# A change to a kernel

A Trainium2 kernel in raw Bass. Each change is traced through the code before it is run; then its result is given, and at the end why.

## The inputs

From the reference program:

~~~python
D_MODEL = 1024
BATCH = 1
SEQ = 512
DEPTH = 1
MIX_WIDTH = D_MODEL
MOBA_HEADS = 4
MOBA_WIDTH = MIX_WIDTH // 4
MOBA_DH = MOBA_WIDTH // MOBA_HEADS
MOBA_BLOCK = 256
MOBA_TOPK = 3
MOBA_Q_CHUNK = 16
MLSTM_HEADS = 4
MLSTM_WIDTH = MIX_WIDTH // 2
MLSTM_DV = MLSTM_WIDTH // MLSTM_HEADS
MLSTM_DQK = MLSTM_DV // 2
MLSTM_CHUNK = 64
MLSTM_CONV = 4
NSA_HEADS = 4
NSA_WIDTH = MIX_WIDTH - MOBA_WIDTH - MLSTM_WIDTH
NSA_DH = NSA_WIDTH // NSA_HEADS
NSA_CMP_LEN = 32
NSA_CMP_STRIDE = 16
NSA_CMP_HIDDEN = 256
NSA_SEL_BLOCK = 64
NSA_TOPN = 8
NSA_WINDOW = 512
NSA_Q_CHUNK = 64
D_FF = 4 * D_MODEL
NORM_EPS = 1e-6
NEG_INF = -1e30
IN_SPLITS = (
    MOBA_WIDTH, MOBA_WIDTH, MOBA_WIDTH,
    MLSTM_HEADS * MLSTM_DQK, MLSTM_HEADS * MLSTM_DQK,
    MLSTM_WIDTH, MLSTM_WIDTH,
    MLSTM_HEADS, MLSTM_HEADS,
    NSA_WIDTH,
    NSA_DH, NSA_DH, NSA_DH, NSA_DH, NSA_DH, NSA_DH,
    3 * NSA_HEADS,
)
D_IN = sum(IN_SPLITS)
kernel_name = 'hybrid_moba_mlstm_nsa_trunk'
def setup_inputs(seed: int = 0) -> dict:
    key = jax.random.key(seed)
    ks = jax.random.split(key, 14)
    f32 = jnp.float32
    def normal(k, shape, scale):
        return jax.random.normal(k, shape, f32) * scale
    qk_width = 2 * MLSTM_HEADS * MLSTM_DQK
    i_bias = normal(ks[5], (DEPTH, MLSTM_HEADS), 0.1)
    f_bias = jnp.linspace(3.0, 6.0, MLSTM_HEADS, dtype=f32)[None, :] + normal(ks[6], (DEPTH, MLSTM_HEADS), 0.1)
    return {
        'x': normal(ks[0], (BATCH, SEQ, D_MODEL), 1.0),
        'norm_g': 1.0 + normal(ks[1], (DEPTH, 4, D_MODEL), 0.02),
        'w_in': normal(ks[2], (DEPTH, D_MODEL, D_IN), D_MODEL ** -0.5),
        'mlstm_conv_w': normal(ks[3], (DEPTH, MLSTM_CONV, qk_width), MLSTM_CONV ** -0.5),
        'mlstm_conv_b': normal(ks[4], (DEPTH, qk_width), 0.02),
        'mlstm_gate_b': jnp.stack([i_bias, f_bias], axis=1),
        'nsa_cmp_pe': normal(ks[7], (DEPTH, 2, NSA_CMP_LEN, NSA_DH), 0.02),
        'nsa_cmp_w1': normal(ks[8], (DEPTH, 2, NSA_CMP_LEN * NSA_DH, NSA_CMP_HIDDEN), (NSA_CMP_LEN * NSA_DH) ** -0.5),
        'nsa_cmp_w2': normal(ks[9], (DEPTH, 2, NSA_CMP_HIDDEN, NSA_DH), NSA_CMP_HIDDEN ** -0.5),
        'head_g': 1.0 + normal(ks[10], (DEPTH, MIX_WIDTH), 0.02),
        'w_out': normal(ks[11], (DEPTH, MIX_WIDTH, D_MODEL), MIX_WIDTH ** -0.5),
        'w_mlp1': normal(ks[12], (DEPTH, D_MODEL, D_FF), D_MODEL ** -0.5),
        'w_mlp2': normal(ks[13], (DEPTH, D_FF, D_MODEL), D_FF ** -0.5),
    }
def setup_inputs(seed=0):
    import zlib
    import numpy as np
    out = dict(_drawn_inputs(seed))
    spreads = {}
    factors = {'mlstm_conv_b': 7.032, 'nsa_cmp_pe': 5.116, 'head_g': 3.844}
    for name, (base, spread) in spreads.items():
        noise = np.random.default_rng([zlib.crc32(name.encode()), seed]).standard_normal(out[name].shape)
        drawn = base * np.exp(spread * noise) if base else spread * noise
        out[name] = jnp.asarray(drawn.astype(out[name].dtype))
    for name, factor in factors.items():
        out[name] = (out[name] * factor).astype(out[name].dtype)
    return out
~~~

## The kernel

This version passes the check below. Parts that the changes do not touch are left out, as marked.

~~~python
from contextlib import ExitStack
import concourse.bass as bass
from concourse import mybir
ALU = mybir.AluOpType
ACT = mybir.ActivationFunctionType
AX = mybir.AxisListType
F32 = mybir.dt.float32
F32R = mybir.dt.float32r
BF16 = mybir.dt.bfloat16
I32 = mybir.dt.int32
P = 128
SEQ = 512
D = 1024
NT = SEQ // P
NC = D // P
DH = 64
DV = 128
HEADS = 4
# ... lines 19 to 23 left out
NP_ = NCMP + 1
# ... lines 25 to 29 left out
C_B, C_LQ, C_LK, C_LO, C_KVS, C_NQ, C_LV, C_MQ, C_MK, C_CMP, C_WO, C_MLP = 0, 2, 3, 4, 6, 7, 8, 10, 11, 12, 16, 20
# ... lines 31 to 34 left out
J_B, J_CONV, J_LO, J_LI, J_LF, J_KV, J_KS, J_NQ, J_GC, J_LV, J_MQ, J_MK, J_MB, J_H = (
# ... lines 36 to 38 left out
READER = "vvvv" "vvvv" "aaaa" "v" "v" "v" "a" "aa" "a" "vvvv" "aa" "vv" "aaaa" "vv"
K_ORDER = [2, 3, 4, 5, 6, 7, 0, 1]
PAIRS = [("sel", 0), ("sel", 1), ("win", 0), ("win", 1), ("moba", 0), ("moba", 1)]
SHARED = (0, 1, C_CMP + 3, C_MLP)
N_NSA = 4
NU = NT * len(PAIRS)
ML_UNITS = [(p, i) for p in range(2) for i in range(NT)]
S_BANK = [0, 1, 2, 3, 7]
# ... lines 47 to 53 stand in the diff
    return c % 3 if c < C_WO + 3 else [1, 2, 0, 3][(c - C_WO) % 4]
def ring_previous(c):
    return c - 3 if c < C_WO + 3 else c - 4
def build(nc, x, norm_g, w_in, conv_w, conv_b, gate_b, cmp_pe, cmp_w1, cmp_w2, head_g, w_out, w1, w2, out):
    ctx = ExitStack()
    with ctx:
        base = (nc.sbuf_base + 63) // 64 * 64
# ... lines 61 to 82 left out
        ident = put("ident", [P, P], F32)
# ... lines 84 to 91 left out
        w2k = put("w2k", [P, 2, 2, DH], F32)
        w2v = put("w2v", [P, 2, DH], F32)
# ... lines 94 to 99 left out
        gt = put("gt", [P, NT, 12], F32)
# ... lines 101 to 116 left out
        mqT = at("mqT", [P, 2, SEQ], F32, o_m)
        mkT = at("mkT", [P, 2, SEQ], F32, o_m + 4096)
        nqT = at("nqT", [P, 2, SEQ], F32, o_m + 8192)
        gain_b = at("gain_b", [P, D], F32, o_m + 8192)
        mq_lo, mk_lo = at("mq_lo", [P, 2, SEQ], F32R, o_m), at("mk_lo", [P, 2, SEQ], F32R, o_m + 4096)
# ... lines 122 to 127 left out
        mq_st = at("mq_st", [P, HEADS, SEQ], F32R, o_m + 22848)
# ... lines 129 to 140 left out
        mk_st = [at("mk_st0", [P, 2, SEQ], F32R, o_m + 8192), at("mk_st1", [P, 2, SEQ], F32R, o_r)]
        junk_w = at("junk_w", [P, D], F32, o_m)
        cexp = at("cexp", [P, NT, 4, NP_], F32, o_r)
        cexpT = at("cexpT", [P, NT, P], F32, o_r + 2048)
        vbd = at("vbd", [P, HEADS * DH], F32, o_r + 4096)
# ... lines 146 to 152 left out
        ps = ctx.enter_context(nc.psum_tensor("ps", [P, 8, 512], F32))
# ... lines 154 to 157 left out
        def half_rows(m):
            return slice(DH * m, DH * m + DH)
# ... lines 160 to 174 left out
        mq_hi, mq_lo_ready, mk_hi, mk_lo_ready = (sem(n) for n in ("mq_hi", "mq_lo_ready", "mk_hi", "mk_lo_ready"))
        nq_in, mk_in, mq_in = sem("nq_in"), [sem("mk_in0"), sem("mk_in1")], [sem("mq_in0"), sem("mq_in1")]
# ... lines 177 to 179 left out
        hi_done, lo_done = sem("hi_done"), sem("lo_done")
# ... lines 181 to 188 left out
        read_v, read_a = sem("read_v"), sem("read_a")
# ... lines 190 to 201 left out
        cs_done, cs_sub, cs_exp, cs_ready = sem("cs_done"), sem("cs_sub"), sem("cs_exp"), sem("cs_ready")
        ct_done, ct_ready, co_done, co_used = sem("ct_done"), sem("ct_ready"), sem("co_done"), sem("co_used")
        ml_s, ml_p, ml_o, ml_used, ml_ss = sem("ml_s"), sem("ml_p"), sem("ml_o"), sem("ml_used"), sem("ml_ss")
        ml_rn, nsa_rn, ml_y, nsa_y, moba_y = (sem(n) for n in ("ml_rn", "nsa_rn", "ml_y", "nsa_y", "moba_y"))
# ... lines 206 to 217 left out
        def reads(n):
            return (read_v if READER[n] == "v" else read_a), READER[:n + 1].count(READER[n])
        def released(c):
            inside = [C_B, C_LO, C_LV, C_CMP, C_CMP + 1, C_CMP + 2, C_WO, C_WO + 1]
            if c in inside:
                return part_used, inside.index(c) + 1
            if c < C_WO:
                return job_done, {C_B + 1: J_B + 4, C_LQ: J_CONV + 2, C_LK: J_CONV + 4, C_LO + 1: J_LO + 4,
                                  C_KVS: J_KS + 1, C_NQ: J_NQ + 2, C_LV + 1: J_LV + 4, C_MQ: J_MQ + 2,
                                  C_MK: J_MK + 2, C_CMP + 3: J_H + 1}[c]
            if c < C_MLP:
                return wo_done, {C_WO + 2: 7, C_WO + 3: 8}[c]
            b, k = divmod(c - C_MLP, PER_BLOCK)
            if k < FB // 2:
                return up_done, FB * b + 2 * (k + 1)
            half, q = divmod(k - FB // 2, 2)
# ... lines 234 to 236 left out
        def chunk_parts(c):
# ... lines 238 to 251 left out
            if c < C_WO:
                l0 = 8 * (c - C_CMP)
                return 256, [((0, 256), cmp_w1[0, j, l0 * DH:(l0 + 8) * DH, :].rearrange("(l d) h -> d l h", d=DH))
                             for j in range(2)]
            if c < C_MLP:
                kset, half = divmod(c - C_WO, 2)
# ... lines 258 to 261 left out
            b, k = divmod(c - C_MLP, PER_BLOCK)
# ... lines 263 to 265 left out
            half, q = divmod(k - FB // 2, 2)
# ... lines 267 to 277 left out
        def _(sp):
            def load_chunk(c):
                if c >= RAW:
                    sp.wait_ge(lo_done, c - RAW + 1)
                    if c - RAW in SHARED:
                        sp.wait_ge(lo_first, SHARED.index(c - RAW) + 1)
# ... lines 284 to 286 left out
                for j, ((n0, n), src) in enumerate(parts):
                    if C_CMP <= c < C_WO:
                        dst = view[DH * j:DH * j + DH, :, :]
                    elif C_WO <= c < C_MLP:
# ... lines 291 to 295 left out
                    sp.dma_start(dst, src).then_inc(raw_in[c % RAW], 16)
            def load_x(t):
                sp.dma_start(xres[:, t, :], x[0, t * P:(t + 1) * P, :]).then_inc(x_in[t], 16)
            load_x(0)
            sp.dma_start(gain_a[:], norm_g[0, 0:1, :].to_broadcast([P, D])).then_inc(gain0_in, 16)
# ... lines 301 to 305 left out
            sp.dma_start(rows[0:16, :], conv_w[0].rearrange("k (c p) -> (k c) p", p=P)).then_inc(small_in, 16)
            sp.dma_start(rows[16:20, :], conv_b[0].rearrange("(c p) -> c p", p=P)).then_inc(small_in, 16)
            sp.dma_start(rows[20:28, :], head_g[0].rearrange("(c p) -> c p", p=P)).then_inc(small_in, 16)
            sp.dma_start(pe_rows[:].rearrange("l (j d) -> l j d", j=2), cmp_pe[0].rearrange("j l d -> l j d")).then_inc(small_in, 16)
            with nc.allow_non_contiguous_dma(reason="eight gate biases"):
                sp.dma_start(gb[:], gate_b[0].rearrange("j h -> h j")).then_inc(small_in, 16)
            load_chunk(2)
            for s in range(2):
                sp.dma_start(w2k[:, :, s, :], cmp_w2[0, 0].rearrange("(t p) d -> p t d", p=P)).then_inc(small_in, 16)
            sp.dma_start(w2v[:], cmp_w2[0, 1].rearrange("(t p) d -> p t d", p=P)).then_inc(small_in, 16)
            for c in range(3, NCHUNK):
                if c == C_WO:
                    sp.wait_ge(hn_ready, NT)
                    sp.dma_start(gain_a[:], norm_g[0, 1:2, :].to_broadcast([P, D])).then_inc(gain1_in, 16)
                    for h in range(HEADS):
                        p, m = divmod(h, 2)
                        sp.wait_ge(nq_lo_ready, h + 1)
                        sp.dma_start(nq_st[half_rows(1 - m), h, :].bitcast(F32), nq_lo[half_rows(m), p, :].bitcast(F32)).then_inc(nq_in, 16)
                if c == C_MLP:
                    for h in range(HEADS):
                        p, m = divmod(h, 2)
                        sp.wait_ge(mk_hi, h + 1)
                        sp.dma_start(mk_st[p][half_rows(1 - m), m, :].bitcast(F32), mk_st[p][half_rows(m), m, :].bitcast(F32)).then_inc(mk_in[p], 16)
                    for h in range(HEADS):
                        p, m = divmod(h, 2)
                        sp.wait_ge(mq_lo_ready, h + 1)
                        sp.dma_start(mq_st[half_rows(1 - m), h, :].bitcast(F32), mq_lo[half_rows(m), p, :].bitcast(F32)).then_inc(mq_in[p], 16)
                if c == C_MLP + 1:
                    sp.wait_ge(s_done, 2 * NU)
                    sp.dma_start(gain_b[:], norm_g[0, 2:3, :].to_broadcast([P, D])).then_inc(gain2_in, 16)
                if c == C_MLP + PER_BLOCK:
                    sp.wait_ge(x1_ready, 2 * NT)
                    sp.dma_start(gain_a[:], norm_g[0, 3:4, :].to_broadcast([P, D])).then_inc(gain3_in, 16)
                load_chunk(c)
            for t in range(NT):
                for k, half in enumerate((1, 0)):
                    sp.wait_ge(res_ready, 2 * t + k + 1)
                    h0 = 512 * half
                    sp.dma_start(out[0, t * P:(t + 1) * P, h0:h0 + 512], xres[:, t, h0:h0 + 512]).then_inc(stored, 16)
            sp.wait_ge(stored, 16 * 2 * NT)
# ... lines 346 to 348 left out
        def _(pool):
            nc.gpsimd.memset(ident[:], 0.0).then_inc(consts, 1)
            pool.wait_ge(consts, 1)
            nc.gpsimd.affine_select(out=ident[:], in_=ident[:], compare_op=ALU.not_equal, fill=1.0, base=0,
# ... lines 353 to 372 left out
            def low_half(c):
# ... lines 374 to 376 left out
                nc.gpsimd.tensor_tensor(ring_l[r][:, n0:n], raw[c % RAW][:, n0:n], ring_h[r][:, n0:n].bitcast(F32),
                                        ALU.subtract).then_inc(lo_done, 1)
            for c in range(C_WO):
                low_half(c)
            for h in range(HEADS):
                pool.wait_ge(w_exp, h + 1)
                for i in range(NT):
                    last = nc.gpsimd.affine_select(out=block_of(W[:, h // 2], h % 2, i, i), in_=block_of(W[:, h // 2], h % 2, i, i), compare_op=ALU.is_ge,
                                                   fill=0.0, base=0, pattern=[[1, P]], channel_multiplier=-1)
# ... lines 386 to 397 stand in the diff
            rn = stat[:, R_NSA:R_NSA + 16].rearrange("p (t h o) -> p t h o", h=HEADS, o=1).to_broadcast([P, NT, HEADS, DH])
            yn = y[:, :, 768:1024].rearrange("p t (h d) -> p t h d", h=HEADS)
            nc.gpsimd.tensor_tensor(yn, yn, rn, ALU.mult).then_inc(nsa_y, 1)
            for c in range(C_MLP, NCHUNK):
                low_half(c)
            pool.wait_ge(gain3_in, 16)
            for t in range(NT):
# ... lines 405 to 407 left out
        def _(act):
            def high_half(c):
                act.wait_ge(raw_in[c % RAW], raw_full(c))
                if c == C_WO + 3:
# ... lines 412 to 415 left out
                nc.scalar.activation(ring_h[r][:, 0:n], raw[c % RAW][:, 0:n], ACT.Copy).then_inc(hi_done, 1)
# ... lines 417 to 427 left out
            def x_high(t):
                act.wait_ge(xt_done, t + 1)
                for b in range(2):
                    nc.scalar.activation(xT_h[:, 4 * b:4 * b + 4, t * P:(t + 1) * P],
                                         ps[:, 2 * t + b, :].rearrange("p (c q) -> p c q", c=4),
                                         ACT.Copy).then_inc(xh_ready, 1)
# ... lines 434 to 462 left out
            act.wait_ge(read_v, J_B + NT)
            nc.scalar.activation(gt[:], zB[:, :, BG:BG + 12], ACT.Sigmoid).then_inc(gates_ready, 1)
            high_half(6)
            for t in range(NT):
                act.wait_ge(job_done, J_LO + t + 1)
                nc.scalar.activation(y[:, t, 256:768], ps[:, (J_LO + t) % 8, :], ACT.Sigmoid).then_inc(read_a, 1)
# ... lines 469 to 476 left out
            for j in range(2):
                for a in range(2):
                    src = ps[DH * j:DH * j + DH, J_KV % 8, :].rearrange("p (n b) -> p b n", b=16)[:, :, a:a + NCMP]
                    nc.scalar.activation(blk_h[DH * j:DH * j + DH, 16 * a:16 * a + 16, j, 0:NCMP], src,
                                         ACT.Copy).then_inc(blkh_ready, 1)
                act.wait_ge(params_ready, 2)
                nc.scalar.activation(blk_h[DH * j:DH * j + DH, :, j, NCMP], peT[DH * j:DH * j + DH, :],
                                     ACT.Copy).then_inc(blkh_ready, 1)
            act.wait_ge(job_done, J_KS + 1)
            nc.scalar.activation(kselT[0:DH, :], ps[0:DH, J_KS % 8, :], ACT.Copy).then_inc(ks_ready, 1)
            nc.scalar.activation(kwinT[DH:P, :], ps[DH:P, J_KS % 8, :], ACT.Copy).then_inc(read_a, 1)
            act.wait_ge(ks_ready, 1)
            act.dma_start(kselT[DH:P, :], kselT[0:DH, :]).then_inc(dup_in, 16)
            act.wait_ge(read_a, reads(J_KS)[1])
            act.dma_start(kwinT[0:DH, :], kwinT[DH:P, :]).then_inc(dup_in, 16)
            high_half(8)
            high_half(9)
            for p in range(2):
                act.wait_ge(job_done, J_NQ + p + 1)
                nc.scalar.activation(nqT[:, p, :], ps[:, (J_NQ + p) % 8, :], ACT.Copy, scale=DH ** -0.5).then_inc(read_a, 1)
            act.wait_ge(job_done, J_GC + 1)
            nc.scalar.activation(gcol[:].rearrange("p t h -> p (t h)"), ps[:, J_GC % 8, 0:16], ACT.Copy).then_inc(gcol_ready, 1)
            nc.scalar.activation(emc[:].rearrange("p t h -> p (t h)"), ps[:, J_GC % 8, 16:32], ACT.Exp,
                                 scale=-1.0).then_inc(read_a, 1)
# ... lines 501 to 503 left out
            for p in range(2):
                act.wait_ge(job_done, J_MQ + p + 1)
                nc.scalar.activation(mqT[:, p, :], ps[:, (J_MQ + p) % 8, :], ACT.Copy, scale=DH ** -0.5).then_inc(read_a, 1)
            high_half(13)
            high_half(14)
            act.wait_ge(job_done, J_MK + 2)
            act.wait_ge(dup_in, 32)
            for k, keys_ in enumerate((kselT, kwinT)):
                nc.scalar.activation(nk_st[:, k, :], keys_[:], ACT.Copy).then_inc(nk_hi, 1)
            for h in range(HEADS):
                p, m = divmod(h, 2)
                if h == 0:
                    act.wait_ge(read_a, reads(J_NQ + 1)[1])
                nc.scalar.activation(nq_st[half_rows(m), h, :], nqT[half_rows(m), p, :], ACT.Copy).then_inc(nq_hi, 1)
            act.wait_ge(gcol_ready, 1)
            for h in range(HEADS):
                act.wait_ge(job_done, J_MB + h + 1)
                for j in range(NT):
# ... lines 522 to 526 left out
                    else:
                        last.then_inc(read_a, 1)
                act.wait_ge(read_a, reads(J_MB + h)[1])
                nc.scalar.activation(zero1[:], zero1[:], ACT.Copy).then_inc(w_exp, 1)
                if h == 1:
                    high_half(15)
            def ml_squares(u):
                p, i = ML_UNITS[u]
                act.wait_ge(ml_used, u + 1)
                for m in range(2):
                    h = 2 * p + m
                    c = SS_ML + HEADS * i + h
                    if 2 * u + m:
# ... lines 540 to 545 stand in the diff
                    nc.scalar.activation(cg[:, 3], cg[:, 2], ACT.Exp, scale=-1.5957691216057308).then_inc(gelu_exp, 1)
                if u == 3:
                    act.wait_ge(kv_cmp, 1)
                    nc.scalar.activation(kcT[:], ps[:, 4, 0:NP_], ACT.Copy).then_inc(kc_ready, 1)
                if u in (3, 4):
                    high_half(C_WO + u - 3)
                if u == 5:
                    act.wait_ge(cs_sub, 1)
# ... lines 554 to 559 stand in the diff
                if s >= 3:
                    act.wait_ge(t_done, s - 2)
                nc.scalar.activation(probs[:, s % 3, 0:w], ps[:, S_BANK[s % 5], 0:w], ACT.Exp,
                                     bias=stat[:, NMAX + s:NMAX + s + 1],
                                     accum_out=stat[:, RSUM + s:RSUM + s + 1]).then_inc(p_ready, 1)
            def copy_t(u):
                g, i = divmod(u, NT)
# ... lines 567 to 569 left out
                nc.scalar.activation(block_of(pT[:, g % 2], 1, i, slice(0, i + 1)),
                                     ps[:, 5, 0:(i + 1) * P].rearrange("p (j q) -> p j q", q=P), ACT.Copy).then_inc(pt_a, 1)
            def copy_o(g):
# ... lines 573 to 575 left out
                nc.scalar.activation(oT[:], ps[:, O_BANK[g], :], ACT.Copy).then_inc(ot_ready, 1)
# ... lines 577 to 581 left out
                if g > 2:
                    act.wait_ge(y_ss, g - 2)
                y0 = (0 if br == "moba" else 768) + P * p
                nc.scalar.activation(ysq[:].rearrange("p (i d) -> p i d", i=NT), y[:, :, y0:y0 + P],
                                     ACT.Square).then_inc(y_sq_ready, 1)
            def y_high(k):
                c = K_ORDER[k]
# ... lines 589 to 613 stand in the diff
                if u + 1 < NU:
                    exp(2 * u + 2)
                if g and i == 2:
                    copy_o(g - 1)
# ... lines 618 to 629 stand in the diff
            copy_o(len(PAIRS) - 1)
            y_high(2)
            y_high(3)
            squares(len(PAIRS) - 1)
            for k in range(4, 8):
                y_high(k)
            def hm_high(t):
                for b in range(2):
                    act.wait_ge(hmt_done, 2 * t + b + 1)
                    nc.scalar.activation(xT_h[:, 4 * b:4 * b + 4, t * P:(t + 1) * P],
                                         ps[:, WO_BANK[t] + b, :].rearrange("p (c q) -> p c q", c=4),
                                         ACT.Copy).then_inc(hmh_ready, 1)
# ... lines 642 to 699 left out
        def _(dve):
# ... lines 701 to 729 left out
            link(nc.vector.memset(blk_h[DH:P, :, 0, :].bitcast(F32), 0.0))
            link(nc.vector.memset(blk_h[0:DH, :, 1, :].bitcast(F32), 0.0))
# ... lines 732 to 738 left out
            def chunk_low(c):
# ... lines 740 to 742 left out
                nc.vector.tensor_tensor(ring_l[r][:, 0:n], raw[c % RAW][:, 0:n], ring_h[r][:, 0:n].bitcast(F32),
                                        ALU.subtract).then_inc(lo_first, 1)
            def x_low(t):
                for b in range(2):
                    dve.wait_ge(xh_ready, 2 * t + b + 1)
                    nc.vector.tensor_tensor(xT_l[:, 4 * b:4 * b + 4, t * P:(t + 1) * P],
                                            ps[:, 2 * t + b, :].rearrange("p (c q) -> p c q", c=4),
                                            xT_h[:, 4 * b:4 * b + 4, t * P:(t + 1) * P].bitcast(F32),
                                            ALU.subtract).then_inc(xl_ready, 1)
# ... lines 752 to 761 left out
            for t in range(NT):
                dve.wait_ge(job_done, J_B + t + 1)
                nc.vector.tensor_copy(zB[:, t, :], ps[:, (J_B + t) % 8, 0:BN]).then_inc(read_v, 1)
# ... lines 765 to 767 left out
            def silu(n):
                dve.wait_ge(conv_sig, n + 1)
                nc.vector.scalar_tensor_tensor(qkT[:, n, :], qkT[:, n, :], 1.0 if n < 2 else DH ** -0.5,
                                               sig[:, n % 2, :], ALU.mult, ALU.mult).then_inc(silu_done, 1)
            for n in range(4):
                dve.wait_ge(conv_lin, n + 1)
                for back in (1, 2, 3):
# ... lines 775 to 779 left out
                    else:
                        ins.then_inc(read_v, 1)
                dve.wait_ge(read_v, reads(J_CONV + n)[1])
# ... lines 783 to 788 left out
            link(nc.vector.tensor_tensor(g_row[:, 1, :], g_row[:, 1, :], g_row[:, 0, :], ALU.subtract))
            link(nc.vector.tensor_tensor_scan(g_row[:, 0, :], g_row[:, 1, :], zero1[0:HEADS, :].to_broadcast([HEADS, SEQ]),
                                              0.0, ALU.add, ALU.add))
            dve.wait_ge(job_done, J_LI + 1)
            nc.vector.scalar_tensor_tensor(g_row[:, 1, :], ps[0:HEADS, J_LI % 8, :], gb[:, 0:1], g_row[:, 0, :],
                                           ALU.add, ALU.subtract).then_inc(read_v, 1)
            dve.wait_ge(read_v, reads(J_LI)[1])
            link(nc.vector.tensor_tensor_scan(g_row[:, 2, :], g_row[:, 1, :], g_row[:, 1, :], 0.0, ALU.max, ALU.max))
            nc.vector.tensor_tensor(g_row[:, 0, :], g_row[:, 0, :], g_row[:, 2, :], ALU.add).then_inc(read_v, 1)
            dve.wait_ge(silu_done, 4)
            link(nc.vector.memset(blk_l[DH:P, :, 0, :].bitcast(F32), 0.0))
            link(nc.vector.memset(blk_l[0:DH, :, 1, :].bitcast(F32), 0.0))
            dve.wait_ge(blkh_ready, 6)
            for j in range(2):
                rs_ = slice(DH * j, DH * j + DH)
                for a in range(2):
                    src = ps[rs_, J_KV % 8, :].rearrange("p (n b) -> p b n", b=16)[:, :, a:a + NCMP]
                    nc.vector.tensor_tensor(blk_l[rs_, 16 * a:16 * a + 16, j, 0:NCMP], src,
                                            blk_h[rs_, 16 * a:16 * a + 16, j, 0:NCMP].bitcast(F32), ALU.subtract)
                last = nc.vector.tensor_tensor(blk_l[rs_, :, j, NCMP], peT[rs_, :], blk_h[rs_, :, j, NCMP].bitcast(F32),
                                               ALU.subtract)
            last.then_inc(read_v, 1)
            for t in range(NT):
                dve.wait_ge(job_done, J_LV + t + 1)
                nc.vector.tensor_copy(lv1[:, t, :, 0:DV], ps[:, (J_LV + t) % 8, :].rearrange("p (h d) -> p h d", h=HEADS)
                                      ).then_inc(read_v, 1)
            for p in range(2):
                dve.wait_ge(job_done, J_MK + p + 1)
                nc.vector.tensor_copy(mkT[:, p, :], ps[:, (J_MK + p) % 8, :]).then_inc(read_v, 1)
            chunk_low(C_CMP + 3)
            for k, keys_ in enumerate((kselT, kwinT)):
                dve.wait_ge(nk_hi, k + 1)
                nc.vector.tensor_tensor(nk_lo[:, k, :], keys_[:], nk_st[:, k, :].bitcast(F32), ALU.subtract).then_inc(nk_lo_ready, 1)
            dve.wait_ge(job_done, J_MB + HEADS)
            for h in range(HEADS):
                p, m = divmod(h, 2)
                r = half_rows(m)
                dve.wait_ge(nq_hi, h + 1)
                nc.vector.tensor_tensor(nq_lo[r, p, :], nqT[r, p, :], nq_st[r, h, :].bitcast(F32), ALU.subtract).then_inc(nq_lo_ready, 1)
            dve.wait_ge(job_done, J_H + 1)
            nc.vector.tensor_copy(hsb[:], ps[0:2 * NP_, J_H % 8, 0:CMP_HID]).then_inc(read_v, 1)
            dve.wait_ge(job_done, J_H + 2)
            nc.vector.tensor_copy(cg[:, 0], ps[:, (J_H + 1) % 8, 0:4 * NP_].rearrange("p (t n) -> p t n", t=2)).then_inc(read_v, 1)
            def gelu():
                dve.wait_ge(read_v, READER.count("v"))
                hv = cg[:, 0].rearrange("p t (j n) -> p (t j) n", n=NP_)
                xv = cg[:, 1].rearrange("p t (j n) -> p (t j) n", n=NP_)
                link(nc.vector.tensor_tensor(xv, hv, hv[:, :, NCMP:NP_].to_broadcast([P, 4, NP_]), ALU.add))
# ... lines 837 to 839 left out
            def gelu_rest():
# ... lines 841 to 846 left out
                for t in range(2):
                    last = nc.vector.tensor_copy(gelr[:, t], gv[:, t, 1:2, :].to_broadcast([P, HEADS, NP_]))
                last.then_inc(gelu_ready, 1)
            def cmp_values():
                link(nc.vector.memset(vbd[:], 0.0))
                dve.wait_ge(kv_cmp, 2)
                for m in range(2):
                    for p in range(2):
                        r, h = 2 * m + p, 2 * p + m
                        last = nc.vector.tensor_copy(vbd[32 * r:32 * r + 32, DH * h:DH * h + DH],
                                                     ps[32 * r:32 * r + 32, 5, 0:DH])
                last.then_inc(vc_ready, 1)
            def cmp_max():
                dve.wait_ge(cs_done, 1)
# ... lines 861 to 864 left out
                for m in range(2):
                    last = nc.vector.tensor_tensor(
                        cexp[:, :, 2 * m:2 * m + 2, :],
                        ps[:, 4 + m, 0:8 * NP_].rearrange("p (i a n) -> p i a n", i=NT, n=NP_),
                        wide[:, 32 + 8 * m:40 + 8 * m].rearrange("p (i a o) -> p i a o", i=NT, o=1).to_broadcast([P, NT, 2, NP_]),
                        ALU.subtract)
                    if m == 0:
                        link(last)
                last.then_inc(cs_sub, 1)
            def cmp_probs():
                dve.wait_ge(cs_exp, 1)
                link(nc.vector.tensor_reduce(wide[:, 32:48], cexp[:].rearrange("p i a n -> p (i a) n"), AX.X, ALU.add))
                link(nc.vector.reciprocal(wide[:, 32:48], wide[:, 32:48]))
                rs = wide[:, 32:48].rearrange("p (i a) -> p i a", i=NT)
                link(nc.vector.tensor_tensor(rs, rs, vis[:].rearrange("p (i o) -> p i o", o=1).to_broadcast([P, NT, 4]), ALU.mult))
                cv = cexp[:].rearrange("p i a n -> p (i a) n")
                nc.vector.tensor_tensor(cv, cv, wide[:, 32:48].rearrange("p (a o) -> p a o", o=1).to_broadcast([P, 16, NP_]),
                                        ALU.mult).then_inc(cs_ready, 1)
            def ml_out(u):
# ... lines 884 to 894 left out
                nc.vector.tensor_tensor(hid[:, i, 2 * p:2 * p + 2, :], ob[:, :, 0:DV], d.to_broadcast([P, 2, DV]),
# ... lines 896 to 919 left out
                    cmp_values()
                if u == 5:
                    cmp_max()
                if u == 6:
                    cmp_probs()
            row_max(0)
            row_max(1)
# ... lines 927 to 939 stand in the diff
                if i == 0 and g >= 2:
                    dve.wait_ge(o_done, g - 1)
                nc.vector.tensor_copy(block_of(pT[:, g % 2], 0, i, slice(0, i + 1)),
                                      ps[:, 4, 0:(i + 1) * P].rearrange("p (j q) -> p j q", q=P)).then_inc(pt_v, 1)
            def coefficients(g):
                br, p = PAIRS[g]
                dve.wait_ge(p_ready, 2 * NT * (g + 1))
# ... lines 947 to 950 left out
                if br != "moba":
                    gates = gt[:].rearrange("p i (h b) -> p i h b", b=3)[:, :, 2 * p:2 * p + 2, 1 if br == "sel" else 2]
                    rv2 = rv.rearrange("p (i m) -> p i m", i=NT)
                    link(nc.vector.tensor_tensor(rv2, rv2, gates, ALU.mult))
            def attn_out(g):
                br, p = PAIRS[g]
                dve.wait_ge(bt_done, g + 1)
                ob = ps[:, O_BANK[g], :].rearrange("p (a d) -> p a d", d=DH)
                rv = stat[:, WK:WK + 8].rearrange("p (a o) -> p a o", o=1).to_broadcast([P, 8, DH])
# ... lines 960 to 965 left out
                else:
                    link(nc.vector.tensor_tensor(work[:].rearrange("p (a d) -> p a d", d=DH), ob, rv, ALU.mult))
# ... lines 968 to 972 left out
                dve.wait_ge(y_sq_ready, g - 1)
                c = SS_MB if br == "moba" else SS_NSA
                sums = stat[:, c:c + 16].rearrange("p (i h) -> p i h", h=HEADS)[:, :, 2 * p:2 * p + 2]
                nc.vector.tensor_reduce(sums, ysq[:].rearrange("p (i m d) -> p i m d", i=NT, m=2), AX.X, ALU.add
                                        ).then_inc(y_ss, 1)
            def y_low(k):
                c = K_ORDER[k]
# ... lines 980 to 996 stand in the diff
                    row_max(2 * u + 3)
# ... lines 998 to 1012 stand in the diff
                if g == N_NSA + 1 and i == 2:
                    dve.wait_ge(y_ss, 2)
                    rsqrt(SS_NSA, R_NSA, 16, DH).then_inc(nsa_rn, 1)
                    dve.wait_ge(nsa_rn, 1)
            last_pair = len(PAIRS) - 1
            y_low(0)
            y_low(1)
# ... lines 1020 to 1026 left out
            link(rsqrt(SS_MB, R_MB, 16, DH))
            ym = y[:, :, 0:256].rearrange("p t (h d) -> p t h d", h=HEADS)
            nc.vector.tensor_tensor(ym, ym, stat[:, R_MB:R_MB + 16].rearrange("p (t h o) -> p t h o", h=HEADS, o=1)
                                    .to_broadcast([P, NT, HEADS, DH]), ALU.mult).then_inc(moba_y, 1)
            for k in range(4, 8):
                y_low(k)
            def hm_low(t):
                for b in range(2):
                    dve.wait_ge(hmh_ready, 2 * t + b + 1)
                    nc.vector.tensor_tensor(xT_l[:, 4 * b:4 * b + 4, t * P:(t + 1) * P],
                                            ps[:, WO_BANK[t] + b, :].rearrange("p (c q) -> p c q", c=4),
                                            xT_h[:, 4 * b:4 * b + 4, t * P:(t + 1) * P].bitcast(F32),
                                            ALU.subtract).then_inc(hml_ready, 1)
# ... lines 1040 to 1091 left out
            for b in range(NB):
                for f in range(FB):
# ... lines 1094 to 1098 left out
                    nc.vector.tensor_tensor(hT_l[:, f, :], sq[:, n % 2, :], hT_h[:, f, :].bitcast(F32),
                                            ALU.subtract).then_inc(hl_ready, 1)
# ... lines 1101 to 1120 left out
        def _(pe):
# ... lines 1122 to 1125 left out
            def bank_free(n):
                if n >= 8:
                    pe.wait_ge(*reads(n - 8))
            def chunk(c):
                pe.wait_ge(lo_done, c + 1)
                if c in SHARED:
                    pe.wait_ge(lo_first, SHARED.index(c) + 1)
                r = ring_slot(c)
                return grid(ring_h[r], c), grid(ring_l[r], c)
            def x_transposes(t):
                pe.wait_ge(hn_ready, t + 1)
                for c in range(NC):
                    last = nc.tensor.transpose(ps[:, 2 * t + c // 4, (c % 4) * P:(c % 4) * P + P], y[:, t, c * P:(c + 1) * P], ident[:])
# ... lines 1139 to 1183 left out
            nc.tensor.transpose(ps[:, PARAM_BANK, 0:28], rows[:], ident[0:28, 0:28])
            nc.tensor.transpose(ps[:, PARAM_BANK, 64:96], pe_rows[:], ident[0:32, 0:32]).then_inc(params_t, 1)
# ... lines 1186 to 1188 left out
            pe.wait_ge(read_v, J_B + NT)
            for job, b0 in ((J_LI, BI), (J_LF, BF)):
                bank_free(job)
                for t in range(NT):
                    last = nc.tensor.transpose(ps[0:HEADS, job % 8, t * P:(t + 1) * P], zB[:, t, b0:b0 + HEADS], ident[:])
# ... lines 1194 to 1197 left out
            pe.wait_ge(read_v, reads(J_LF)[1])
            for k, r in enumerate((1, 0)):
                for t in range(NT):
                    c = 16 * k + HEADS * t
                    last = nc.tensor.transpose(ps[:, J_GC % 8, c:c + HEADS], g_row[:, r, t * P:(t + 1) * P], ident[0:HEADS, 0:HEADS])
            last.then_inc(job_done, 1)
            token_group(J_LV, C_LV, 512)
            feature_group(J_MQ, C_MQ)
            feature_group(J_MK, C_MK)
# ... lines 1207 to 1218 left out
            pe.wait_ge(read_v, reads(J_H)[1])
            for t in range(2):
                last = nc.tensor.transpose(ps[:, (J_H + 1) % 8, 2 * NP_ * t:2 * NP_ * (t + 1)],
                                           hsb[:, t * P:(t + 1) * P], ident[0:2 * NP_, 0:2 * NP_])
            last.then_inc(job_done, 1)
            def ml_scores(u):
# ... lines 1225 to 1227 left out
                for j in range(i + 1):
                    for m in range(2):
                        r = slice(DH * m, DH * m + DH)
# ... lines 1231 to 1244 left out
            def score(s):
                u, m = divmod(s, 2)
                g, i = divmod(u, NT)
# ... lines 1248 to 1252 left out
                if br == "moba" and i == 0 and m == 0:
                    pe.wait_ge(mk_in[p], 32)
                    pe.wait_ge(mk_lo_ready, 2 * p + 2)
                    pe.wait_ge(mq_in[p], 32)
                r, bank = half_rows(m), S_BANK[s % 5]
                if br == "moba":
                    q, kh, kl = mq_st[:, 2 * p + m], mk_st[p][:, m], mk_lo[r, p]
                else:
                    b = ("sel", "win").index(br)
# ... lines 1262 to 1266 left out
            pe.wait_ge(read_v, READER.count("v"))
            pe.wait_ge(read_a, READER.count("a"))
            pe.wait_ge(silu_done, 4)
            ml_scores(0)
            for u in range(len(ML_UNITS)):
                if u + 1 < len(ML_UNITS):
                    ml_scores(u + 1)
                if u == 3:
# ... lines 1275 to 1279 left out
                    for t in range(2):
                        last = nc.tensor.matmul(ps[:, 5, 0:DH], gelr[:, t].rearrange("p h n -> p (h n)"), w2v[:, t, :],
# ... lines 1282 to 1284 left out
                if u == 4:
# ... lines 1286 to 1290 left out
                    for i in range(NT):
                        for p in range(2):
                            for m in range(2):
                                r = slice(DH * m, DH * m + DH)
# ... lines 1295 to 1297 left out
                    last.then_inc(cs_done, 1)
                if u == 6:
                    pe.wait_ge(nk_lo_ready, 2)
                    pe.wait_ge(nq_in, 16 * HEADS)
                    pe.wait_ge(ml_p, 14)
                    score(0)
                    score(1)
# ... lines 1305 to 1320 stand in the diff
                if u >= 1:
                    pe.wait_ge(pt_a if m else pt_v, u)
                for j in range(u % NT + 1):
                    last = nc.tensor.transpose(ps[:, 4 + m, j * P:(j + 1) * P], probs[:, s % 3, j * P:(j + 1) * P], ident[:])
# ... lines 1325 to 1330 stand in the diff
                    pe.wait_ge(pt_a if m else pt_v, NT * (g + 1))
                    v0 = {"sel": BS, "win": BW, "moba": BV + DH * (2 * p + m)}[br]
                    for j in range(NT):
                        last = nc.tensor.matmul(ps[DH * m:DH * m + DH, O_BANK[g], j * P:SEQ], zB[:, j, v0:v0 + DH],
                                                block_of(pT[:, g % 2], m, slice(j, NT), j), start=(j == 0), stop=True,
                                                skip_group_check=(j > 0))
                if 1 in members:
                    last.then_inc(o_done, 1)
            def back(g):
                pe.wait_ge(ot_ready, g + 1)
                for i in range(NT):
                    last = nc.tensor.transpose(ps[:, O_BANK[g], i * P:(i + 1) * P], oT[:, i * P:(i + 1) * P], ident[:])
                last.then_inc(bt_done, 1)
            def y_transposes(k):
                c = K_ORDER[k]
# ... lines 1346 to 1352 stand in the diff
                for m in range(2):
                    s = 2 * u + m
                    if s + 4 < 2 * NU:
                        score(s + 4)
# ... lines 1357 to 1362 stand in the diff
                        pe.wait_ge(ml_y, 2)
                        y_transposes(0)
                        y_transposes(1)
            def project(t, half, k_lo, k_hi):
                for k in range(k_lo, k_hi):
                    kset, kk = divmod(k, 4)
                    wh, wl = grid(ring_h[ring_slot(C_WO + 2 * kset + half)], C_WO), grid(ring_l[ring_slot(C_WO + 2 * kset + half)], C_WO)
# ... lines 1370 to 1376 left out
            def hm_transposes(t):
                for b in range(2):
                    pe.wait_ge(hm_ready, 2 * t + b + 1)
                    for c in range(4):
                        last = nc.tensor.transpose(ps[:, WO_BANK[t] + b, c * P:c * P + P],
                                                   ow[:, t % 2, (4 * b + c) * P:(4 * b + c + 1) * P], ident[:])
# ... lines 1383 to 1394 left out
            pe.wait_ge(lo_done, C_WO + 4)
# ... lines 1396 to 1477 left out
def kernel(**inputs):
# ... lines 1479 to 1483 left out
    for name in _INS:
        a = np.ascontiguousarray(inputs[name])
        arrays[f"in_{name}"] = a
        args.append(nc.dram_tensor(f"in_{name}", a.shape, mybir.dt.from_np(a.dtype), kind="ExternalInput").ap())
    o = nc.dram_tensor("out_0", (1, SEQ, D), F32, kind="ExternalOutput").ap()
# ... lines 1489 to 1491 left out
~~~

## The check

Each version is built for the chip and then run in the instruction-level simulator with its race detector on. The run must end, and the outputs must be finite and agree with the reference within bounds. A version can fail by a data race, a semaphore race, a deadlock, NaN or inf, wrong values, a read of memory that it has not written, or a refusal by the build. The simulator fills memory that was never written with NaN and refuses most reads of bytes that still belong to an earlier tile.

## Change 1, to the kernel above

~~~diff
--- before.py
+++ after.py
@@ -47,7 +47,8 @@
 O_BANK = [6, 6, 6, 6, 6, 7]
 WO_BANK = [0, 6, 2, 4]
 YT_BANK = [3, 0, 2, 3, 4, 5, 2, 3]
-MB_UNITS = [2, 3, 4, 5, 8, 9, 10, 11]
+CT_S, CO_S = 1, (4, 7)
+MB_UNITS = [1, 2, 8, 9, 10, 11]
 EARLY_F, EARLY_T = 4, 2
 SETS = [(0, 1, 6, 7), (2, 3, 4, 5)]
 def ring_slot(c):
@@ -386,12 +387,37 @@
                 last.then_inc(w_ready, 1)
             low_half(C_WO)
             low_half(C_WO + 1)
+            def moba_low(n):
+                p, m = divmod(n % HEADS, 2)
+                r = half_rows(m)
+                if n < HEADS:
+                    pool.wait_ge(mk_hi, n + 1)
+                    if n:
+                        pool.wait_ge(mk_lo_ready, n)
+                    else:
+                        pool.wait_ge(lo_done, C_WO + 2)
+                    nc.gpsimd.tensor_tensor(mk_lo[r, p, :], mkT[r, p, :], mk_st[p][r, m, :].bitcast(F32), ALU.subtract
+                                            ).then_inc(mk_lo_ready, 1)
+                else:
+                    pool.wait_ge(mq_hi, n - HEADS + 1)
+                    if n > HEADS:
+                        pool.wait_ge(mq_lo_ready, n - HEADS)
+                    else:
+                        pool.wait_ge(ml_y, 2)
+                    nc.gpsimd.tensor_tensor(mq_lo[r, p, :], mqT[r, p, :], mq_st[r, n - HEADS, :].bitcast(F32), ALU.subtract
+                                            ).then_inc(mq_lo_ready, 1)
+            for n in range(HEADS):
+                moba_low(n)
+            pool.wait_ge(mk_lo_ready, HEADS)
             pool.wait_ge(ml_rn, 1)
             rn = stat[:, R_ML:R_ML + 16].rearrange("p (t h o) -> p t h o", h=HEADS, o=1).to_broadcast([P, NT, HEADS, DV])
             nc.gpsimd.tensor_tensor(hid[:], hid[:], rn, ALU.mult).then_inc(ml_y, 1)
             pool.wait_ge(ml_y, 1)
             yml = y[:, :, 256:768].rearrange("p t (h d) -> p t h d", h=HEADS)
             nc.gpsimd.tensor_tensor(yml, yml, hid[:], ALU.mult).then_inc(ml_y, 1)
+            for n in range(HEADS, 2 * HEADS):
+                moba_low(n)
+            pool.wait_ge(mq_lo_ready, HEADS)
             low_half(C_WO + 2)
             low_half(C_WO + 3)
             pool.wait_ge(nsa_rn, 1)
@@ -540,6 +566,21 @@
                         act.wait_ge(ml_ss, 2 * u + m)
                     nc.scalar.activation(junkb[:, 0:DV], hid[:, i, h, :], ACT.Square,
                                          accum_out=stat[:, c:c + 1]).then_inc(ml_ss, 1)
+            def moba_high(n):
+                p, m = divmod(n % HEADS, 2)
+                r = half_rows(m)
+                if n == 0:
+                    act.wait_ge(cs_done, 1)
+                    act.wait_ge(read_v, reads(J_MK + 1)[1])
+                if n == 2:
+                    act.wait_ge(co_done, 2)
+                if n == HEADS:
+                    act.wait_ge(ml_y, 2)
+                    act.wait_ge(read_a, reads(J_MQ + 1)[1])
+                if n < HEADS:
+                    nc.scalar.activation(mk_st[p][r, m, :], mkT[r, p, :], ACT.Copy).then_inc(mk_hi, 1)
+                else:
+                    nc.scalar.activation(mq_st[r, n - HEADS, :], mqT[r, p, :], ACT.Copy).then_inc(mq_hi, 1)
             for u in range(len(ML_UNITS)):
                 if u == 1:
                     act.wait_ge(gelu_arg, 1)
@@ -554,6 +595,8 @@
                     nc.scalar.activation(cexp[:], cexp[:], ACT.Exp).then_inc(cs_exp, 1)
                 if u >= 1:
                     ml_squares(u - 1)
+                if u >= 6:
+                    moba_high(u - 6)
             def exp(s):
                 w = (s // 2 % NT + 1) * P
                 act.wait_ge(mx_done, s + 1)
@@ -589,25 +632,8 @@
                 act.wait_ge(yt_done, k + 1)
                 nc.scalar.activation(xT_h[:, c, :], ps[:, YT_BANK[k], :], ACT.Copy,
                                      scale=cols[:, 20 + c:21 + c]).then_inc(yh_ready, 1)
-            def moba_high(n):
-                p, m = divmod(n % HEADS, 2)
-                r = half_rows(m)
-                if n == 0:
-                    act.wait_ge(cs_done, 1)
-                    act.wait_ge(read_v, reads(J_MK + 1)[1])
-                if n == 2:
-                    act.wait_ge(co_done, 2)
-                if n == HEADS:
-                    act.wait_ge(ml_y, 2)
-                    act.wait_ge(read_a, reads(J_MQ + 1)[1])
-                if n < HEADS:
-                    nc.scalar.activation(mk_st[p][r, m, :], mkT[r, p, :], ACT.Copy).then_inc(mk_hi, 1)
-                else:
-                    nc.scalar.activation(mq_st[r, n - HEADS, :], mqT[r, p, :], ACT.Copy).then_inc(mq_hi, 1)
             exp(0)
             exp(1)
-            act.wait_ge(ct_done, 1)
-            nc.scalar.activation(cexpT[:].rearrange("p t q -> p (t q)"), ps[:, 4, :], ACT.Copy).then_inc(ct_ready, 1)
             ml_squares(len(ML_UNITS) - 1)
             for u in range(NU):
                 g, i = divmod(u, NT)
@@ -618,12 +644,15 @@
                 if u + 1 < NU:
                     exp(2 * u + 3)
                 copy_t(u)
+                if u == 0:
+                    act.wait_ge(ct_done, 1)
+                    nc.scalar.activation(cexpT[:].rearrange("p t q -> p (t q)"), ps[:, 6, :], ACT.Copy).then_inc(ct_ready, 1)
                 if g >= 2 and i == 0:
                     squares(g - 2)
                 if u in (11, 15):
                     high_half(C_WO + 2 + (u == 15))
                 if u in MB_UNITS:
-                    moba_high(MB_UNITS.index(u))
+                    moba_high(2 + MB_UNITS.index(u))
             y_high(0)
             y_high(1)
             squares(len(PAIRS) - 2)
@@ -927,13 +956,14 @@
             ml_out(len(ML_UNITS) - 1)
             dve.wait_ge(ml_used, len(ML_UNITS))
             row_max(2)
-            for i in range(NT):
-                dve.wait_ge(co_done, i // 2 + 1)
-                last = nc.vector.tensor_tensor(
-                    y[:, i, 768:1024].rearrange("p (h d) -> p h d", h=HEADS),
-                    ps[:, 5 - i // 2, 256 * (i % 2):256 * (i % 2) + 256].rearrange("p (h d) -> p h d", h=HEADS),
-                    gt[:, i, :].rearrange("p (h b) -> p h b", b=3)[:, :, 0:1].to_broadcast([P, HEADS, DH]), ALU.mult)
-            last.then_inc(co_used, 1)
+            def cmp_gated(half):
+                dve.wait_ge(co_done, half + 1)
+                for i in (2 * half, 2 * half + 1):
+                    last = nc.vector.tensor_tensor(
+                        y[:, i, 768:1024].rearrange("p (h d) -> p h d", h=HEADS),
+                        ps[:, 6, 256 * (i % 2):256 * (i % 2) + 256].rearrange("p (h d) -> p h d", h=HEADS),
+                        gt[:, i, :].rearrange("p (h b) -> p h b", b=3)[:, :, 0:1].to_broadcast([P, HEADS, DH]), ALU.mult)
+                last.then_inc(co_used, 1)
             def copy_t(u):
                 g, i = divmod(u, NT)
                 dve.wait_ge(t_done, 2 * u + 1)
@@ -980,17 +1010,6 @@
                 dve.wait_ge(yh_ready, k + 1)
                 nc.vector.scalar_tensor_tensor(xT_l[:, c, :], ps[:, YT_BANK[k], :], cols[:, 20 + c:21 + c],
                                                xT_h[:, c, :].bitcast(F32), ALU.mult, ALU.subtract).then_inc(yl_ready, 1)
-            def moba_low(n):
-                p, m = divmod(n % HEADS, 2)
-                r = half_rows(m)
-                if n < HEADS:
-                    dve.wait_ge(mk_hi, n + 1)
-                    nc.vector.tensor_tensor(mk_lo[r, p, :], mkT[r, p, :], mk_st[p][r, m, :].bitcast(F32), ALU.subtract
-                                            ).then_inc(mk_lo_ready, 1)
-                else:
-                    dve.wait_ge(mq_hi, n - HEADS + 1)
-                    nc.vector.tensor_tensor(mq_lo[r, p, :], mqT[r, p, :], mq_st[r, n - HEADS, :].bitcast(F32), ALU.subtract
-                                            ).then_inc(mq_lo_ready, 1)
             for u in range(NU):
                 g, i = divmod(u, NT)
                 if u + 1 < NU:
@@ -998,15 +1017,15 @@
                 if u + 2 < NU:
                     row_max(2 * u + 4)
                 copy_t(u)
+                if u in (2, 4):
+                    cmp_gated(u // 2 - 1)
                 if g and i == 3:
                     attn_out(g - 1)
-                if u - 1 in MB_UNITS:
-                    moba_low(MB_UNITS.index(u - 1))
                 if g and i == 1:
                     coefficients(g - 1)
                 if g >= 2 and i == 1:
                     head_sums(g - 2)
-                if u == 3:
+                if u == 1:
                     dve.wait_ge(ml_ss, 16)
                     rsqrt(SS_ML, R_ML, 16, DV).then_inc(ml_rn, 1)
                     dve.wait_ge(ml_rn, 1)
@@ -1305,16 +1324,19 @@
                 if u == 7:
                     score(2)
                     score(3)
-                    pe.wait_ge(cs_ready, 1)
-                    for i in range(NT):
-                        last = nc.tensor.transpose(ps[:, 4, i * P:(i + 1) * P], cexp[:, i].rearrange("p a n -> p (a n)"), ident[:])
-                    last.then_inc(ct_done, 1)
-            pe.wait_ge(ct_ready, 1)
-            for i in range(NT):
-                last = nc.tensor.matmul(ps[:, 5 - i // 2, 256 * (i % 2):256 * (i % 2) + 256], cexpT[:, i, :], vbd[:],
-                                        start=True, stop=True)
-                if i % 2 == 1:
-                    last.then_inc(co_done, 1)
+            def cmp_transposes():
+                pe.wait_ge(cs_ready, 1)
+                for i in range(NT):
+                    last = nc.tensor.transpose(ps[:, 6, i * P:(i + 1) * P], cexp[:, i].rearrange("p a n -> p (a n)"), ident[:])
+                last.then_inc(ct_done, 1)
+            def cmp_out(half):
+                pe.wait_ge(ct_ready, 1)
+                if half:
+                    pe.wait_ge(co_used, 1)
+                for i in (2 * half, 2 * half + 1):
+                    last = nc.tensor.matmul(ps[:, 6, 256 * (i % 2):256 * (i % 2) + 256], cexpT[:, i, :], vbd[:],
+                                            start=True, stop=True)
+                last.then_inc(co_done, 1)
             def transposes(s):
                 u, m = divmod(s, 2)
                 pe.wait_ge(p_ready, s + 1)
@@ -1325,6 +1347,8 @@
                 last.then_inc(t_done, 1)
             def values(g, members=(0, 1)):
                 br, p = PAIRS[g]
+                if g == 0 and 0 in members:
+                    pe.wait_ge(co_used, 2)
                 if g and 0 in members and O_BANK[g] == O_BANK[g - 1]:
                     pe.wait_ge(bt_used, g)
                 for m in members:
@@ -1346,7 +1370,7 @@
                 for t in range(NT):
                     last = nc.tensor.transpose(ps[:, YT_BANK[k], t * P:(t + 1) * P], y[:, t, c * P:(c + 1) * P], ident[:])
                 last.then_inc(yt_done, 1)
-            pe.wait_ge(co_used, 1)
+            pe.wait_ge(cs_sub, 1)
             pe.wait_ge(ml_used, len(ML_UNITS))
             for u in range(NU):
                 g, i = divmod(u, NT)
@@ -1357,6 +1381,10 @@
                     if m == 0 and g and i in (1, 2):
                         values(g - 1, (i - 1,))
                     transposes(s)
+                    if s == CT_S:
+                        cmp_transposes()
+                    if s in CO_S:
+                        cmp_out(CO_S.index(s))
                     if m == 1 and g and i == 3:
                         back(g - 1)
                     if u == NU - 2 and m == 1:
~~~

### Trace

1. Hunks in order.
- Constants: `CT_S, CO_S = 1, (4, 7)`; `MB_UNITS` becomes `[1, 2, 8, 9, 10, 11]`, six entries.
- Pool: `moba_low` moves here, n 0..3 before the `ml_rn` wait, n 4..7 after the second `ml_y`. Touches mk_lo/mkT, mq_lo/mqT, mk_st, mq_st, `mk_lo_ready`, `mq_lo_ready`.
- ACT: `moba_high` is defined earlier; n = 0, 1 run at ML units 6, 7, and n = 2..7 at `MB_UNITS`. The cexpT copy moves to u = 0 of the NU loop and reads bank 6.
- DVE: the compressed output becomes `cmp_gated(half)` at u = 2, 4 from bank 6; `moba_low` is gone; the ML rsqrt goes from u = 3 to u = 1.
- PE: `cmp_transposes` follows transposes(1), `cmp_out(0)` follows s = 4, `cmp_out(1)` follows s = 7, all on bank 6; `values(0)` waits `co_used` 2; the wait before the NU loop becomes `cs_sub` 1.

2. Overlays of the new early write. mk_st0 at o_m+8192 is 2*512*4 = 4096 bytes, exactly nqT. `moba_high(0)` now runs at ML unit 6. Can a reader of nqT still be running? The PE readers are the compressed scores, and `act.wait_ge(cs_done, 1)` is there. The ACT readers (`nq_hi`) come earlier on the same FIFO engine. The DVE readers (`nq_lo`) precede every `ml_out` on DVE, and `ml_squares(5)` has waited `ml_used` 6 just before. DVE is strict FIFO, as the Trainium skill's PSUM page says, and ACT itself has waited for `ml_ss` 11, raised by its own squares after the `nq_hi` copies, so those reads are over.

3. Source of that copy. mkT comes from DVE, and `act.wait_ge(read_v, reads(J_MK + 1)[1])` is kept. `cs_done` is raised at PE unit 4, so ACT unit 6 is not ahead of it in a cycle.

4. Pool operands. `mk_lo[r, p, :]`, `mkT[r, p, :]` and `mk_st[p][r, m, :]` are SBUF, on partitions 0..63 or 64..127, 512 elements each. No PSUM operand appears, so GpSimd may run them. The subtraction is in place (mk_lo lies on mkT), element for element. The matching high part is ordered by `pool.wait_ge(mk_hi, n + 1)`. The mq side has `mq_hi` likewise.

5. mk_st1 at o_r covers o_r..o_r+4096, which is cexp (4*4*32*4 = 2048 bytes) plus cexpT (2048 bytes). Hence `moba_high(2)`, whose slice lies on cexp, must follow all reads of cexp, and `moba_high(3)`, whose slice lies on cexpT, all reads of cexpT by `cmp_out`. The line that covers both is `if n == 2: act.wait_ge(co_done, 2)`. Data safety holds, but where does that wait now sit? `moba_high(2 + MB_UNITS.index(u))` with index 0 puts n = 2 at ACT u = 1.

6. Run ACT by hand.
- Before the loop: exp(0), exp(1), then `ml_squares(7)`. `p_ready` = 2.
- u = 0: exp(2), exp(3), copy_t(0), wait `ct_done` 1, cexpT copy. `p_ready` = 4.
- u = 1: exp(4), exp(5), copy_t(1), then `moba_high(2)`, which waits `co_done` 2. `p_ready` = 6.
- u = 2 would hold exp(6), exp(7), which lie behind that wait in ACT's stream.

7. Run PE by hand. Each s does score(s+4), then transposes(s), which waits `pe.wait_ge(p_ready, s + 1)`.
- s = 0, 1: need `p_ready` 1, 2. After s = 1, `cmp_transposes` waits `cs_ready` and raises `ct_done`; ACT at u = 0 can pass.
- s = 4: needs `p_ready` 5, present after exp(4). `cmp_out(0)` waits `ct_ready` 1 and raises `co_done` to 1.
- s = 5: needs `p_ready` 6, present.
- s = 6: needs `p_ready` 7. Only exp(6) gives it, and ACT has not reached it.
- s = 7: `cmp_out(1)` would raise `co_done` to 2, behind the stuck s = 6.

8. Can anything else raise either counter? `.then_inc(co_done, 1)` stands only in `cmp_out`, called for s in (4, 7), once each. `p_ready` is raised only in `exp`, one per call. Could the second half be reached another way? `CO_S.index(s)` gives half 1 only at s = 7, after transposes(7). So ACT waits for PE s = 7, PE s = 6 waits for ACT u = 2, and ACT u = 2 follows ACT's wait. The cycle does not depend on timing. The printed loop bodies are contiguous here, with no hidden line between exp and `moba_high`.

9. Correctness of the count: with MB index 0 at u = 1 the deciding number is 6 exps issued against 8 needed to pass s = 7. Even u = 2 would require exp(7) only, so the first entry alone, u = 1, closes the cycle.

10. Remaining places, briefly. Pool stops too: `moba_low(2)` waits `mk_hi` 3, so `ml_rn` is never consumed and `ml_y` never rises. DVE proceeds to `copy_t(3)`, which needs t_done 7, and stops. SP waits at `mk_hi` 3 if it gets that far.

11. Banks 4 and 5 at s = 0, 1: the DVE score reads end with `cs_sub`, which PE waits for; the earlier `cmp_values` read of bank 5 precedes it on DVE; the kcT read of bank 4 is ACT's and feeds the scores through `kc_ready` (the waiting PE line is left out). Bank 6: PE waits `ml_used` 8 before the loop, and which banks the ML units use is in left-out lines. `cmp_out(0)` rewrites bank 6 after `ct_ready`, `cmp_out(1)` after `co_used` 1, and `values(0)` after `co_used` 2. These are ordered. The rsqrt at DVE u = 1 waits `ml_ss` 16, which ACT raises before its NU loop, so it can pass.

12. Weighing. No race shows in the printed lines before the stop. The circular wait (ACT u = 1 on `co_done` 2, PE s = 6 on `p_ready` 7) occurs on every schedule. The forecast is that the run would never end: a deadlock.

Verdict before the run: it deadlocks (chance of passing: 3 in 100).

### Result

The version deadlocked.

~~~text
DeadlockException: Deadlock detected!
simulate(): machine quiescent with 17 timeline(s) still parked — deadlock:
  core 0 I-1766: parked on SemWait { wait: SyncWait { sync_type: semaphore, id: 185, ant_name: Some("t_done"), wait_mode: sem_ge_imm, wait_value: Some(7), wait_reg: None }, receive_overhead_ns: 7 }
  core 0 I-216: parked on SemWait { wait: SyncWait { sync_type: semaphore, id: 117, ant_name: Some("mk_hi"), wait_mode: sem_ge_imm, wait_value: Some(3), wait_reg: None }, receive_overhead_ns: 0 }
  core 0 I-3505: parked on SemWait { wait: SyncWait { sync_type: semaphore, id: 184, ant_name: Some("p_ready"), wait_mode: sem_ge_imm, wait_value: Some(7), wait_reg: None }, receive_overhead_ns: 12 }
  core 0 I-403: parked on SemWait { wait: SyncWait { sync_type: semaphore, id: 117, ant_name: Some("mk_hi"), wait_mode: sem_ge_imm, wait_value: Some(3), wait_reg: None }, receive_overhead_ns: 8 }
[cut]
~~~

## Trying a fix

Steps 6 to 9 found it: `p_ready` 7 is PE's transposes(6), `t_done` 7 DVE's copy_t(3), both `mk_hi` 3 waits want moba_high(2), placed at u = 1 by `MB_UNITS`. The message is cut. Its first entry must follow exp(7).

~~~diff
--- before.py
+++ after.py
@@ -49,5 +49,5 @@
 YT_BANK = [3, 0, 2, 3, 4, 5, 2, 3]
 CT_S, CO_S = 1, (4, 7)
-MB_UNITS = [1, 2, 8, 9, 10, 11]
+MB_UNITS = [2, 3, 8, 9, 10, 11]
 EARLY_F, EARLY_T = 4, 2
 SETS = [(0, 1, 6, 7), (2, 3, 4, 5)]
~~~

At u = 2, ACT issues exp(6), exp(7) and copy_t(2) before waiting for `co_done` 2. PE then has `p_ready` 8 and `pt_a` 3 for s = 7; DVE's cmp_gated(0) supplies `co_used` 1 after s = 4. n = 3 moves to u = 3; n = 4 to 7 stay. Main risk: an overlay race in left-out lines, hidden by the early stop, from earlier mk_st0 writes or Pool's subtractions. Passing is likely. Chance of passing: 85 in 100.

The patched version passed the check.

The run confirms that starting at u = 2 breaks the cycle: exp(7) is issued before ACT waits. The overlay race that the forecast feared in left-out lines did not show; the patched version was not run on a chip. The patch cures the fault. It gives up one unit of earliness for n = 2 and n = 3, which still run before their old places, u = 4 and 5.

## Why change 1 failed

The deciding rule comes from the code: an engine's stream cannot pass its own wait, so what the producer needs from that engine has to be issued ahead of the wait. Before the change PE raised both `co_done` counts before its NU loop, so no exp of that loop stood between ACT's wait and its producer. A chip would hang too: the waits cannot be satisfied.

The trace in hindsight. The forecast was right, and steps 6 to 8 decided it. Two timelines on `mk_hi` likely settle step 10's doubt whether SP gets "that far"; the message does not name the engines.

Step 9's remark on u = 2 holds: exps through `exp(7)` make 8, and the patched version passed with that entry.

Step 2 lists the readers of nqT; SP's DMA reads `nq_lo`, whose address is in left-out lines, and is not one of them; the passing run reported no race there. Step 11 leaves the ML units' banks and a PE wait open, and the passing run showed no fault there either.

To carry over. When a wait moves earlier in an engine's stream, or its producer moves later in another engine's stream, count the increments the waiting engine has issued before the wait against those the producer needs to reach its increment.
